# Reordering of tile 1's output projection, residual copy-out, transposes and router matmuls

A Trainium2 kernel in raw Bass, reviewed for correctness before it was run.

## The reference

~~~python
import math
import jax, jax.numpy as jnp
from jax import lax
import numpy as np
D_MODEL = 1024
BATCH = 1
SEQ = 256
DEPTH = 1
D_MIX = D_MODEL
ATT_HEADS = 8
HEAD_DIM = 64
D_ATT = ATT_HEADS * HEAD_DIM
CONV_GROUPS = 8
D_CONV = D_MIX - D_ATT
CONV_WIDTH = 31
Q_BLOCK = 128
N_EXPERTS = 32
TOP_K = 4
D_FF = 1024
SWIGLU_LIMIT = 7.0
SWIGLU_ALPHA = 1.702
RMS_EPS = 1e-6
LN_EPS = 1e-5
MASK_VALUE = -1e30
D_IN = 3 * D_ATT + ATT_HEADS + 2 * D_CONV
kernel_name = "hybrid_fox_conformer_moe_layer"
def rmsnorm(x, g):
    xf = x.astype(jnp.float32)
    y = xf * lax.rsqrt(jnp.mean(xf * xf, axis=-1, keepdims=True) + RMS_EPS)
    return (y * g.astype(jnp.float32)).astype(x.dtype)
def layernorm(x, g, b):
    xf = x.astype(jnp.float32)
    mu = jnp.mean(xf, axis=-1, keepdims=True)
    var = jnp.mean(jnp.square(xf - mu), axis=-1, keepdims=True)
    y = (xf - mu) * lax.rsqrt(var + LN_EPS)
    return (y * g.astype(jnp.float32) + b.astype(jnp.float32)).astype(x.dtype)
def forgetting_attention(q, k, v, log_f):
    B, H, T, Dh = q.shape
    scale = 1.0 / math.sqrt(Dh)
    c = lax.cumsum(log_f, axis=2)
    k_pos = jnp.arange(T)
    n_blocks = T // Q_BLOCK
    def one_block(i):
        start = i * Q_BLOCK
        q_blk = lax.dynamic_slice_in_dim(q, start, Q_BLOCK, axis=2)
        c_blk = lax.dynamic_slice_in_dim(c, start, Q_BLOCK, axis=2)
        s = jnp.einsum('bhqd,bhkd->bhqk', q_blk, k).astype(jnp.float32) * scale
        s = s + c_blk[..., :, None] - c[..., None, :]
        q_pos = start + jnp.arange(Q_BLOCK)
        causal = k_pos[None, :] <= q_pos[:, None]
        s = jnp.where(causal, s, MASK_VALUE)
        p = jax.nn.softmax(s, axis=-1).astype(v.dtype)
        return jnp.einsum('bhqk,bhkd->bhqd', p, v)
    o = lax.map(one_block, jnp.arange(n_blocks))
    o = jnp.transpose(o, (1, 0, 3, 2, 4))
    return o.reshape(B, T, H * Dh)
def conformer_conv(glu_in, w_dw, b_dw, ln_g, ln_b):
    a, g = jnp.split(glu_in, 2, axis=-1)
    u = a * jax.nn.sigmoid(g)
    y = lax.conv_general_dilated(
        u, w_dw[:, None, :], window_strides=(1,),
        padding=[(CONV_WIDTH - 1, 0)],
        dimension_numbers=('NWC', 'WIO', 'NWC'),
        feature_group_count=D_CONV) + b_dw
    y = layernorm(y, ln_g, ln_b)
    return jax.nn.silu(y)
def moe_ffn(x, w_router, b_router, w_gu, b_gu, w_down, b_down):
    logits = (x @ w_router + b_router).astype(jnp.float32)
    top_vals, top_idx = lax.top_k(logits, TOP_K)
    top_w = jax.nn.softmax(top_vals, axis=-1)
    gates = jnp.sum(jax.nn.one_hot(top_idx, N_EXPERTS, dtype=jnp.float32)
                    * top_w[..., None], axis=1).astype(x.dtype)
    def expert(acc, params):
        wgu_e, bgu_e, wd_e, bd_e, gate_e = params
        h = x @ wgu_e + bgu_e
        hg, hu = h[:, :D_FF], h[:, D_FF:]
        hg = jnp.minimum(hg, SWIGLU_LIMIT)
        hu = jnp.clip(hu, -SWIGLU_LIMIT, SWIGLU_LIMIT)
        act = (hu + 1.0) * (hg * jax.nn.sigmoid(SWIGLU_ALPHA * hg))
        y = act @ wd_e + bd_e
        return acc + gate_e[:, None] * y, None
    acc0 = jnp.zeros_like(x)
    out, _ = lax.scan(expert, acc0, (w_gu, b_gu, w_down, b_down, gates.T))
    return out
def setup_inputs(seed: int = 0) -> dict:
    key = jax.random.key(seed)
    ks = jax.random.split(key, 20)
    f32 = jnp.float32
    nrm = lambda k, shape, s: jax.random.normal(k, shape, f32) * s
    return {
        "x": nrm(ks[0], (BATCH, SEQ, D_MODEL), 1.0),
        "norm_mix_g": 1.0 + nrm(ks[1], (D_MODEL,), 0.02),
        "w_in": nrm(ks[2], (D_MODEL, D_IN), D_MODEL ** -0.5),
        "b_f": jax.random.uniform(ks[3], (ATT_HEADS,), f32, 1.0, 5.0),
        "b_glu": nrm(ks[4], (2 * D_CONV,), 0.02),
        "w_dw": nrm(ks[5], (CONV_WIDTH, D_CONV), CONV_WIDTH ** -0.5),
        "b_dw": nrm(ks[6], (D_CONV,), 0.02),
        "ln_g": 1.0 + nrm(ks[7], (D_CONV,), 0.02),
        "ln_b": nrm(ks[8], (D_CONV,), 0.02),
        "w_out": nrm(ks[9], (D_MIX, D_MODEL), D_MIX ** -0.5),
        "norm_ffn_g": 1.0 + nrm(ks[10], (D_MODEL,), 0.02),
        "w_router": nrm(ks[11], (D_MODEL, N_EXPERTS), D_MODEL ** -0.5),
        "b_router": nrm(ks[12], (N_EXPERTS,), 0.01),
        "w_gu": nrm(ks[13], (N_EXPERTS, D_MODEL, 2 * D_FF), D_MODEL ** -0.5),
        "b_gu": nrm(ks[14], (N_EXPERTS, 2 * D_FF), 0.02),
        "w_down": nrm(ks[15], (N_EXPERTS, D_FF, D_MODEL), D_FF ** -0.5),
        "b_down": nrm(ks[16], (N_EXPERTS, D_MODEL), 0.02),
        "norm_final_g": 1.0 + nrm(ks[17], (D_MODEL,), 0.02),
    }
def reference(x, norm_mix_g, w_in, b_f, b_glu, w_dw, b_dw, ln_g, ln_b, w_out,
              norm_ffn_g, w_router, b_router, w_gu, b_gu, w_down, b_down,
              norm_final_g):
    B, T, D = x.shape
    h = x
    for _ in range(DEPTH):
        xn = rmsnorm(h, norm_mix_g)
        proj = xn @ w_in
        o0 = 0
        q = proj[..., o0:o0 + D_ATT]; o0 += D_ATT
        k = proj[..., o0:o0 + D_ATT]; o0 += D_ATT
        v = proj[..., o0:o0 + D_ATT]; o0 += D_ATT
        f_logit = proj[..., o0:o0 + ATT_HEADS]; o0 += ATT_HEADS
        glu_in = proj[..., o0:o0 + 2 * D_CONV] + b_glu
        heads = lambda t: jnp.transpose(t.reshape(B, T, ATT_HEADS, HEAD_DIM), (0, 2, 1, 3))
        log_f = jax.nn.log_sigmoid((f_logit + b_f).astype(jnp.float32))
        log_f = jnp.transpose(log_f, (0, 2, 1))
        att_o = forgetting_attention(heads(q), heads(k), heads(v), log_f)
        conv_o = conformer_conv(glu_in, w_dw, b_dw, ln_g, ln_b)
        mixed = jnp.concatenate([att_o, conv_o], axis=-1)
        h = h + mixed @ w_out
        hn = rmsnorm(h, norm_ffn_g).reshape(B * T, D)
        h = h + moe_ffn(hn, w_router, b_router, w_gu, b_gu, w_down, b_down).reshape(B, T, D)
    return rmsnorm(h, norm_final_g)
_drawn_inputs = setup_inputs
def setup_inputs(seed=0):
    import zlib
    import numpy as np
    out = dict(_drawn_inputs(seed))
    spreads = {}
    factors = {'b_gu': 5.555, 'b_down': 6.379, 'norm_final_g': 2.869}
    for name, (base, spread) in spreads.items():
        noise = np.random.default_rng([zlib.crc32(name.encode()), seed]).standard_normal(out[name].shape)
        drawn = base * np.exp(spread * noise) if base else spread * noise
        out[name] = __import__('jax').numpy.asarray(drawn.astype(out[name].dtype))
    for name, factor in factors.items():
        out[name] = (out[name] * factor).astype(out[name].dtype)
    return out
~~~

## The kernel before

This version failed with a data race:

~~~text
PsumBankConflict: PSUM bank conflict (core 0): DVE READ(resid) and the earlier PE WRITE(resid) both use PSUM bank 3, partitions 0-31, and nothing orders them: the earlier instruction is PE instruction #322 and engine DVE is only synchronized with PE instructions through #318. Two engines may not access one 2048-byte PSUM bank within the same 32-partition quadrant at the same time, reads included and whether or not their bytes overlap (here partitions 0-127 on PE and 0-127 on DVE): the bank is one single-ported RAM per partition and the hardware does not arbitrate. On trn2 the NEFF runs to completion and NRT reports TRAINIUM_NC_ERROR_TYPE_PSUM_COLLISION (NRT_EXEC_COMPLETED_WITH_ERR, code 1004), a colliding read can return corrupted data and a colliding Activation or DVE write is mostly dropped; measured for every pairing of a PE write, an Activation read or write and a DVE read or write in one block, clean across quadrants and across banks. Order the two with a semaphore wait, or put them on different banks. (neuron-cc's scheduler fences such pairs, in a pass concourse does not run; Tile serializes the accesses to each PSUM bank.)
Prior Instruction I-2595 :  PE Matmult out=[dt.float32@resid_set+1538:[[2048, 128], [4, 128], [1, 2]]] in=[dt.float32@ring_set+44546:[[45056, 128], [4, 128], [1, 2]], dt.float32@main_set+7040:[[8192, 128], [1, 128]]] start_tensor_calc=False stop_tensor_calc=False tile_size=(128, 128) tile_position=(0, 0)  update:S[h_done]++1
[cut]
~~~

Parts that the change does not touch are left out, as marked.

~~~python
from contextlib import ExitStack
import concourse.bass as bass
import numpy as np
from concourse import mybir
F32 = mybir.dt.float32
BF16 = mybir.dt.bfloat16
I32 = mybir.dt.int32
U32 = mybir.dt.uint32
ALU = mybir.AluOpType
ACT = mybir.ActivationFunctionType
AX = mybir.AxisListType
P = 128
TOP_K = 4
Q_BLOCK = 128
SWIGLU_LIMIT = 7.0
SWIGLU_ALPHA = 1.702
RMS_EPS = 1e-6
LN_EPS = 1e-5
MASK_VALUE = -1e30
SENTINEL = 3e38
SLOTS = 11
SLOT = 4096
UNIT = 2048
BLOCK = 512
CAP = 64
def hybrid_layer(nc, x, norm_mix_g, w_in, b_f, b_glu, w_dw, b_dw, ln_g, ln_b, w_out, norm_ffn_g,
                 w_router, b_router, w_gu, b_gu, w_down, b_down, norm_final_g, out):
    _, SEQ, D = x.shape
    HEADS = b_f.shape[0]
    D_CONV = b_dw.shape[0]
    D_ATT = D - D_CONV
    DH = D_ATT // HEADS
    TAPS = w_dw.shape[0]
    E = w_router.shape[1]
    D_FF = w_down.shape[1]
    TB = SEQ // P
    KB = D // P
    CB = D_CONV // P
    FB = D_FF // P
    HALF = D // 2
    PAD = TAPS - 1
    SCALE = float(DH) ** -0.5
    assert SEQ == 2 * P == 2 * Q_BLOCK and D == D_FF == 1024 and D_ATT == D_CONV == HALF == 512
    assert DH == 64 and SEQ % CAP == 0 and E <= P
    PIECES = ["glu_a", "glu_g", "q", "k", "v", "out_conv", "out_att"]
    PIECE_COLS = {"q": 0, "k": D_ATT, "v": 2 * D_ATT,
                  "glu_a": 3 * D_ATT + HEADS, "glu_g": 3 * D_ATT + HEADS + D_CONV}
    F_COL = 3 * D_ATT
    PIECE_SLOT = {"glu_a": 2, "glu_g": 3, "q": 4, "k": 5, "v": 6, "out_conv": 9, "out_att": 10}
    UP_UNITS, DOWN_UNITS = KB, FB // 2
    UNITS = UP_UNITS + DOWN_UNITS
    RING = 2 * SLOTS
    UP_GROUP, DOWN_GROUP = 4, 4
    PAIRS = E // 2
    assert E % 2 == 0
    SEQUENCE = [(e, u) for e in range(E - 2) for u in range(UNITS)]
# ... lines 57 to 59 left out
    PLACE = {unit_: n for n, unit_ in enumerate(SEQUENCE)}
    UP_SPARE, DOWN_SPARE, ROW_SPARE = PLACE[0, UP_UNITS - 1], PLACE[0, UNITS - 1], PLACE[1, UNITS - 1]
    SPARES = (UP_SPARE, DOWN_SPARE, ROW_SPARE)
    FIRST_LAP = [n for n in range(RING + len(SPARES)) if n not in SPARES]
    LAP_END = RING + len(SPARES)
    GAIN_PLACE = UNITS * E + UNITS
    SINGLES, FINE_UP_TO, FINE_FROM = (UNITS * 2 + 8, UNITS * 3 + 2), UNITS * 8, UNITS * (E - 2)
# ... lines 67 to 87 left out
    SIZES = load_sizes()
    LOADS = [(sum(SIZES[:k]), size) for k, size in enumerate(SIZES)]
    FIRSTS = {first: k for k, (first, _) in enumerate(LOADS)}
    LOAD_SEMS = 20
# ... lines 92 to 98 left out
    GROUPS = [(0, [0, 1, 2, 3]), (0, [4, 5, 6, 7])] + [(1, [h, h + 1]) for h in range(0, HEADS, 2)]
    with ExitStack() as ctx:
        def sb(name, shape, dt):
            return ctx.enter_context(nc.sbuf_tensor(name, shape, dt))
        def sem(name):
            return ctx.enter_context(nc.semaphore(name))
# ... lines 105 to 131 left out
        ROWS_SLOT, CONV_SLOT, KEYS_SLOT = 1, 7, 8
# ... lines 133 to 144 left out
        conv_y = blocks(10, 2).rearrange("p (c t) -> p c t", c=CB)
        att_y = blocks(12, 2).rearrange("p (c t) -> p c t", c=CB)
        conv_odd = blocks(12, 2).rearrange("p (c t) -> p c t", c=CB)
        early_probs = blocks(12, 2).rearrange("p (b n) -> p b n", b=2)
# ... lines 149 to 153 left out
        lent = sb("lent", [P, 2, BLOCK], F32)
        bgu_rows = sb("bgu_rows", [P, HALF], F32)
        bgu_wide = spare[:, :]
        assert 4 * E == P
# ... lines 158 to 168 left out
        G_MIX, B_A, B_G, B_DW, LN_G, LN_B, G_FFN = 0, 8, 12, 16, 20, 24, 28
# ... lines 170 to 173 left out
        bf_col = sb("bf_col", [HEADS, 1], F32)
        wr_sb = lent[:, 0, 4 * CAP:4 * CAP + KB * E].rearrange("p (k e) -> p k e", k=KB)
        br_row = sb("br_row", [P, E], F32)
        stat = sb("stat", [P, 16], F32)
        amax = lent[:, 1, 456:480].rearrange("p (g n) -> p g n", n=4)
        asum = lent[:, 1, 480:504].rearrange("p (g n) -> p g n", n=4)
        assert len(GROUPS) == 6 and HEADS == 8 and TB * (E + 8 - TOP_K) == 72
        logits = sb("logits", [P, TB, E + 8 - TOP_K], F32)
        others = lent[:, 1, 384:384 + TB * (E + 8 - TOP_K)].rearrange("p (t e) -> p t e", t=TB)
# ... lines 183 to 194 left out
        resid = ctx.enter_context(nc.psum_tensor("resid", [P, TB, D], F32))
        work = ctx.enter_context(nc.psum_tensor("work", [P, 4, 512], F32))
        GATE_BANK, UP_BANK, TURN_BANK, OUT_BANK = range(4)
        S_BANKS, T_BANK, O_BANK = (2, 3, 1, 2, 1, 2), 3, 0
        def act_bank(n):
            return TURN_BANK if isinstance(n, int) and n < E - 1 else GATE_BANK
        x_in = [sem(f"x_in{t}") for t in range(TB)]
        vecs_in, dw_in, wf_in, bf_in = sem("vecs_in"), sem("dw_in"), sem("wf_in"), sem("bf_in")
# ... lines 203 to 209 left out
        BDOWN_EXPERT = 4
# ... lines 211 to 222 left out
        probs_turned, probs_t_ready, att_done, att_copied = sem("probs_turned"), sem("probs_t_ready"), sem("att_done"), sem("att_copied")
        conv_added, h_done, h_copied, h_squared, h_mean, h_root, h_scale = sem("conv_added"), sem("h_done"), sem("h_copied"), sem("h_squared"), sem("h_mean"), sem("h_root"), sem("h_scale")
        h1_copied, h_turned, ht_ready = sem("h1_copied"), sem("h_turned"), sem("ht_ready")
        part_act, part_dve, part_pool, part_last = sem("part_act"), sem("part_dve"), sem("part_pool"), sem("part_last")
        logits_done, route_done, route_copied, part_rest = sem("logits_done"), sem("route_done"), sem("route_copied"), sem("part_rest")
        top_step, top_diff, top_exp, gates_ready = sem("top_step"), sem("top_diff"), sem("top_exp"), sem("gates_ready")
        sentinels_ready, choice_step = sem("sentinels_ready"), sem("choice_step")
        chosen_ready = sem("chosen_ready")
        places_done, gates_turned, gates_t_ready, place_ready, over_ready = sem("places_done"), sem("gates_turned"), sem("gates_t_ready"), sem("place_ready"), sem("over_ready")
        select_ready, gathered, tok_t_ready = sem("select_ready"), sem("gathered"), sem("tok_t_ready")
        weighted_ready, weighted_turned, scatter_ready = sem("weighted_ready"), sem("weighted_turned"), sem("scatter_ready")
        gate_clamped, up_clamped, sig_ready, glu_ready, act_ready = sem("gate_clamped"), sem("up_clamped"), sem("sig_ready"), sem("glu_ready"), sem("act_ready")
        act_turned, act_t_ready, y_ready, scattered = sem("act_turned"), sem("act_t_ready"), sem("y_ready"), sem("scattered")
        y_last, extra_sel_ready, bgu_ready = sem("y_last"), sem("extra_sel_ready"), sem("bgu_ready")
        o_squared, o_mean, o_root, o_scale, result_ready = sem("o_squared"), sem("o_mean"), sem("o_root"), sem("o_scale"), sem("result_ready")
        o_gained, last_ready = sem("o_gained"), sem("last_ready")
        last_half_ready = sem("last_half_ready")
        FIRST = 2
        OPS = TAPS - FIRST + 2
        BANK_OF = {n: (n - 1) % 4 for n in range(1, 10)} | {10: 1, 11: 0}
        LN_BANK = 2
        HALVES = 2 * TB
        HT_BANKS = ((1, 2), (0, 1))
        LOGITS_BANKS, SUM_AT = (3, 2), 256
        TOP_AT = 8 - TOP_K
        H1_CUTS = [slice(0, HALF), slice(HALF, HALF + 2 * P), slice(HALF + 2 * P, D)]
        def piece(name):
            return slot_of_piece(name).rearrange("p (k n) -> p k n", k=4 if name.startswith("out") else KB)
        def chunk(s):
            return ring[:, s * SLOT:(s + 1) * SLOT]
        def slot_of_piece(name):
            return chunk(PIECE_SLOT[name])
        def probs(g):
            return (early_probs if g < 2 else late_probs)[:, g % 2, :]
        def experts_over(eng):
            eng.wait_ge(over_ready, 1)
            return eng.value_load(over_all[0:1, 0:1], min_val=0, max_val=E)
        def extras(eng, one, total):
            with eng.If(total > 0):
                with eng.Fori(0, E) as e:
                    more = eng.value_load(over[0:1, 0, bass.ds(e, 1)], min_val=0, max_val=1)
                    before = eng.value_load(over[0:1, 1, bass.ds(e, 1)], min_val=0, max_val=E)
                    with eng.If(more > 0):
                        with eng.Fori(0, SEQ // CAP - 1) as r:
                            one(e, r + 1, before * (SEQ // CAP - 1) + r)
        block = ctx.enter_context(nc.Block())
        @block.sync
        def _(sp):
            for t in range(TB):
                sp.dma_start(x_sb[:, t, :], x[0, t * P:(t + 1) * P, :]).then_inc(x_in[t], 16)
            at = 0
            for vec, n in ((norm_mix_g, KB), (b_glu, 2 * CB), (b_dw, CB), (ln_g, CB), (ln_b, CB)):
                sp.dma_start(vec_rows[at:at + n, :], vec.rearrange("(a p) -> a p", p=P)).then_inc(vecs_in, 16)
                at += n
            sp.dma_start(gain_rows, norm_ffn_g.rearrange("(m q) -> m q", q=4 * P)).then_inc(vecs_in, 16)
            sp.dma_start(dw_rows, w_dw).then_inc(dw_in, 16)
            for half in range(2):
                for name in PIECES[:2]:
                    c = PIECE_COLS[name] + 256 * half
                    src = w_in[:, c:c + 256].rearrange("(k p) n -> p k n", p=P)
                    sp.dma_start(piece(name)[:, :, 256 * half:256 * half + 256], src).then_inc(glu_in[half][name], 16)
            for name in PIECES[2:]:
                if name.startswith("out"):
                    first = D_ATT if name == "out_conv" else 0
                    src = w_out[first:first + HALF, :].rearrange("(k p) n -> p k n", p=P)
                else:
                    c = PIECE_COLS[name]
                    src = w_in[:, c:c + 512].rearrange("(k p) n -> p k n", p=P)
                sp.dma_start(piece(name), src).then_inc(piece_in[name], 16)
                if name == "q":
                    for h in range(2):
                        sp.dma_start(bgu_wide[2 * E * h:2 * E * (h + 1), :], b_gu.rearrange("e (r n) -> (e r) n", n=D_FF)).then_inc(bgu_in, 16)
            released_slots = {ROWS_SLOT: ((vecs_turned, 1), (taps_turned, 1)),
# ... lines 296 to 298 left out
                        KEYS_SLOT: ((tap_done, CB * OPS), (decay_in, 32), (scores_done, len(GROUPS))),
                        PIECE_SLOT["out_conv"]: ((conv_added, 1),), PIECE_SLOT["out_att"]: ((h_done, 4),)}
            released = {FIRST_LAP[2 * slot]: used for slot, used in released_slots.items()}
            def rows_of(first, size):
# ... lines 303 to 365 left out
        def _(pool):
# ... lines 367 to 403 left out
            pool.wait_ge(part_act, 2)
            nc.gpsimd.tensor_tensor(hn_parts[0][2], hn[0], hn_parts[0][1], ALU.subtract).then_inc(part_pool, 1)
            second = slice(HALF, D)
            pool.wait_ge(h_scale, 2)
            pool.wait_ge(probs_t_ready, len(GROUPS))
            nc.gpsimd.tensor_scalar(scaled_half, hn[1][:, second], stat[:, 15:16], None, ALU.mult).then_inc(part_rest, 1)
            pool.wait_ge(part_rest, 1)
            pool.wait_ge(part_act, 4)
            nc.gpsimd.tensor_tensor(hn[1][:, second], scaled_half, hn_parts[1][0][:, second], ALU.subtract).then_inc(part_rest, 1)
            pool.wait_ge(o_scale, 1)
            for h in range(2):
# ... lines 415 to 418 left out
        def _(act):
# ... lines 420 to 440 left out
            for t in range(TB):
                nc.scalar.activation(resid[:, t, :], x_sb[:, t, :], ACT.Copy).then_inc(x_added, 1)
            act.dma_start(wr_sb[:, :, :].rearrange("p (m b) n -> p m (b n)", b=4), w_router.rearrange("(m p b) n -> p m (b n)", p=P, b=4)).then_inc(router_in, 16)
            act.dma_start(br_row[:, :], b_router.partition_broadcast(P)).then_inc(router_in, 16)
            act.wait_ge(f_done, 1)
# ... lines 446 to 528 left out
            def square_h1(n):
                act.wait_ge(h1_copied, n + 1)
                cut = H1_CUTS[n]
                mean_square(hn[1][:, cut], squares_junk[1][:, cut], (stat[:, 9:10], stat[:, 0:1], stat[:, 2:3])[n], h_squared)
            def copy_route(t):
                act.wait_ge(route_done, t + 1)
                nc.scalar.activation(route_parts[:, t, :], work[:, LOGITS_BANKS[t], 0:P], ACT.Copy).then_inc(route_copied, 1)
            def cast_first_part(t, cut):
                act.wait_ge(h_scale, t + 1)
                nc.scalar.activation(hn_parts[t][0][:, cut], hn[t][:, cut], ACT.Copy, scale=stat[:, 14 + t:15 + t]).then_inc(part_act, 1)
            def cast_second_part(t, cut, rest, rests):
                act.wait_ge(rest, rests)
                nc.scalar.activation(hn_parts[t][1][:, cut], hn[t][:, cut], ACT.Copy).then_inc(part_act, 1)
            whole, halves = slice(0, D), (slice(0, HALF), slice(HALF, D))
            act.wait_ge(h_copied, 1)
# ... lines 544 to 626 left out
        def _(dve):
            V = nc.vector
# ... lines 629 to 686 left out
            for c in range(CB):
                dve.wait_ge(taps_started, 2 * c + 2)
                for j in range(FIRST, TAPS):
# ... lines 690 to 692 left out
                    V.scalar_tensor_tensor(acc, u_pad[:, c, j:j + SEQ], dw_cols[:, c, j:j + 1], acc, ALU.mult, ALU.add)\
                        .then_inc(tap_done, 1)
                    if j == TAPS // 2 and c + 1 < CB:
                        glu(c + 1)
                    if (c, j) == (CB - 1, TAPS - 6):
# ... lines 698 to 731 left out
            dve.wait_ge(ln_step, 3)
            for c in range(CB):
                V.scalar_tensor_tensor(conv_y[:, c, :], conv_y[:, c, :], cols[:, LN_G + c:LN_G + c + 1], ln_s[:, 0, :],
                                       ALU.mult, ALU.mult).then_inc(normed, 1)
            copy_turned(0)
            for c in range(CB):
                dve.wait_ge(swish_sig, c + 1)
                V.scalar_tensor_tensor(conv_y[:, c, :], conv_y[:, c, :], cols[:, LN_B + c:LN_B + c + 1], ln_tmp[:, c, :],
                                       ALU.add, ALU.mult).then_inc(conv_ready, 1)
            row_max(2)
            copy_turned(1)
            for g in range(3, len(GROUPS) + 2):
                if g < len(GROUPS):
                    row_max(g)
                if g <= len(GROUPS):
                    normalise(g - 1)
                if g > 3:
                    copy_turned(g - 2)
            steps = [0]
            def then(ins):
                steps[0] += 1
                ins.then_inc(top_step, 1)
                dve.wait_ge(top_step, steps[0])
            dve.wait_ge(router_in, 32)
            def copy_h_turned(t, g):
                dve.wait_ge(h_turned, 2 * t + g + 1)
                V.tensor_tensor(h_t[t][:, 4 * g:4 * g + 4, :], work[:, HT_BANKS[t][g], :].rearrange("p (k t) -> p k t", k=4),
                                cols[:, G_FFN + 4 * g:G_FFN + 4 * g + 4].unsqueeze(2).to_broadcast([P, 4, P]),
                                ALU.mult).then_inc(ht_ready, 1)
            def less_first_part(t, cut, casts):
                dve.wait_ge(part_act, casts)
                V.scalar_tensor_tensor(hn[t][:, cut], hn[t][:, cut], stat[:, 14 + t:15 + t], hn_parts[t][0][:, cut],
                                       ALU.mult, ALU.subtract).then_inc(part_dve, 1)
            def third_part(t, cut, casts):
                dve.wait_ge(part_act, casts)
                V.tensor_tensor(hn_parts[t][2][:, cut], hn[t][:, cut], hn_parts[t][1][:, cut], ALU.subtract).then_inc(part_last, 1)
            whole, halves = slice(0, D), (slice(0, HALF), slice(HALF, D))
            def scale_logits(t):
                dve.wait_ge(logits_done, t + 1)
                V.scalar_tensor_tensor(logits[:, t, 0:E], work[:, LOGITS_BANKS[t], SUM_AT:SUM_AT + E], stat[:, 14 + t:15 + t], br_row[:, :],
                                       ALU.mult, ALU.add).then_inc(choice_step, 1)
            def find_largest(t, scaled):
                dve.wait_ge(choice_step, scaled)
                V.max(out=top8[:, t, :], in_=logits[:, t, :]).then_inc(choice_step, 1)
            def strike_largest(t, found):
                dve.wait_ge(choice_step, found)
                V.match_replace(out=others[:, t, :], in_to_replace=top8[:, t, :], in_values=logits[:, t, :], imm_value=-SENTINEL)\
                    .then_inc(choice_step, 1)
            def choose():
                dve.wait_ge(sentinels_ready, 1)
                scale_logits(0)
                find_largest(0, 1)
                scale_logits(1)
                strike_largest(0, 2)
                find_largest(1, 3)
                strike_largest(1, 5)
                dve.wait_ge(choice_step, 6)
                V.tensor_tensor(chosen_b[:, :, :], others[:, :, 0:E], logits[:, :, 0:E], ALU.not_equal).then_inc(chosen_ready, 1)
                less_first_part(1, halves[0], 3)
                dve.wait_ge(chosen_ready, 1)
            def neighbours(view):
                return view.rearrange("p (m j b) -> p m b j", j=P, b=4)
            def interleaved(view):
                return view.rearrange("p (m b j) -> p m b j", j=P, b=4)
            dve.wait_ge(h_done, 1)
            V.tensor_copy(interleaved(hn[0]), neighbours(resid[:, 0, :])).then_inc(h_copied, 1)
            copy_h_turned(0, 0)
            copy_h_turned(0, 1)
            inv_rms(0, stat[:, 8:9], (stat[:, 10:11], stat[:, 12:13]), stat[:, 14:15], h_squared, h_mean, h_root, h_scale)
            less_first_part(0, whole, 1)
            dve.wait_ge(h_done, 2)
            V.tensor_copy(interleaved(hn[1][:, halves[0]]), neighbours(resid[:, 1, halves[0]])).then_inc(h1_copied, 1)
            def copy_quarter(q):
                dve.wait_ge(h_done, 3 + q)
                V.tensor_copy(hn[1][:, H1_CUTS[1 + q]].rearrange("p (b j) -> p b j", j=P),
                              resid[:, 1, HALF:D].rearrange("p (j b) -> p b j", b=4)[:, 2 * q:2 * q + 2, :]).then_inc(h1_copied, 1)
            copy_quarter(0)
            dve.wait_ge(h_squared, 2)
            V.tensor_scalar(stat[:, 1:2], stat[:, 9:10], 1.0 / D, RMS_EPS, ALU.mult, ALU.add).then_inc(h_mean, 1)
            dve.wait_ge(h_mean, 2)
            dve.wait_ge(h_squared, 3)
            V.tensor_scalar(stat[:, 3:4], stat[:, 0:1], 1.0 / D, stat[:, 1:2], ALU.mult, ALU.add).then_inc(h_mean, 1)
            copy_quarter(1)
            copy_h_turned(1, 0)
            dve.wait_ge(h_mean, 3)
            dve.wait_ge(h_squared, 4)
            V.tensor_scalar(stat[:, 11:12], stat[:, 2:3], 1.0 / D, stat[:, 3:4], ALU.mult, ALU.add).then_inc(h_mean, 1)
            copy_h_turned(1, 1)
            dve.wait_ge(h_root, 2)
            V.reciprocal(stat[:, 15:16], stat[:, 13:14]).then_inc(h_scale, 1)
            dve.wait_ge(route_done, 2)
            V.tensor_copy(route_parts[:, 1, :], work[:, LOGITS_BANKS[1], 0:P]).then_inc(route_copied, 1)
            dve.wait_ge(h_scale, 2)
            choose()
            dve.wait_ge(places_done, 1)
            V.tensor_tensor(place[:, :, 0:E], work[:, TURN_BANK, 0:TB * E].rearrange("p (t e) -> p t e", t=TB), chosen_b[:, :, :],
                            ALU.mult).then_inc(place_ready, 1)
            dve.wait_ge(place_ready, 1)
            def select_tokens(e, r, g):
                dve.wait_ge(gathered, g)
                for t in range(TB):
                    done = V.tensor_scalar(select[:, t, :], count[:, bass.ds(r * CAP, CAP)], place[:, t, bass.ds(e, 1)], None,
                                           ALU.is_equal)
                done.then_inc(select_ready, 1)
            def weigh_tokens(e, r, parity, turned_before):
                if turned_before is not None:
                    dve.wait_ge(weighted_turned, turned_before)
                for t in range(TB):
                    done = V.tensor_scalar(weighted[:, t, parity * CAP:(parity + 1) * CAP], count[:, bass.ds(r * CAP, CAP)],
                                           place[:, t, bass.ds(e, 1)], gates[:, t, bass.ds(e, 1)], ALU.is_equal, ALU.mult)
                done.then_inc(weighted_ready, 1)
            def expert_pass(n, used):
# ... lines 844 to 851 left out
                V.scalar_tensor_tensor(gate_h.rearrange("p (b j) -> p j b", b=4), up_h.rearrange("p (j b) -> p j b", b=4), 1.0,
                                       sig_h.rearrange("p (j b) -> p j b", b=4), ALU.add, ALU.mult).then_inc(act_ready, 1)
            def copy_tokens(g, rows=slice(0, KB)):
                dve.wait_ge(gathered, g + 1)
                V.tensor_tensor(tok_t[:, rows, :], work[:, OUT_BANK, :].rearrange("p (k c) -> p k c", k=KB)[:, rows, :],
                                cols[:, G_FFN + rows.start:G_FFN + rows.stop].unsqueeze(2).to_broadcast([P, rows.stop - rows.start, CAP]),
                                ALU.mult).then_inc(tok_t_ready, 1)
            select_tokens(0, 0, 0)
            dve.wait_ge(part_rest, 2)
            third_part(1, halves[0], 5)
            third_part(1, halves[1], 6)
            V.tensor_tensor(weights[:, :, :], logits[:, :, 0:E], top8[:, :, TOP_AT:TOP_AT + 1].to_broadcast([P, TB, E]), ALU.subtract)\
                .then_inc(top_diff, 1)
            copy_tokens(0, slice(0, KB // 2))
            copy_tokens(0, slice(KB // 2, KB))
            dve.wait_ge(top_exp, 1)
            then(V.tensor_tensor(weights[:, :, :], weights[:, :, :], chosen_b[:, :, :], ALU.mult))
# ... lines 869 to 906 left out
            def gained(t, h):
                half = slice(h * HALF, (h + 1) * HALF)
                dve.wait_ge(o_squared, 2 * t + h + 1)
                V.tensor_tensor(result[:, t, half], resid[:, t, half], final_gain[:, half], ALU.mult).then_inc(o_gained, 1)
            for t in range(TB):
                gained(t, 0)
# ... lines 913 to 921 left out
                if t == TB - 1:
                    dve.wait_ge(o_gained, 2 * t + 1)
                    V.tensor_scalar(result[:, t, 0:HALF], result[:, t, 0:HALF], stat[:, 10 + t:11 + t], None, ALU.mult).then_inc(last_ready, 1)
        @block.tensor
        def _(pe):
            def mm(out_, lhsT, rhs, start, stop):
                return nc.tensor.matmul(out_, lhsT, rhs, start=start, stop=stop, skip_group_check=True)
            def keep_warm(n, out_):
# ... lines 930 to 974 left out
            def add_f_parts():
                pe.wait_ge(f_sum_ready, 1)
                pe.wait_ge(f_copied, 1)
                mm(work[0:HEADS, 0, 0:SEQ], f_sum[:, :], f_parts, True, True).then_inc(proj_done, 1)
            for c in range(CB):
                if c == 2:
# ... lines 981 to 998 left out
            def channel_mean(at):
                return mm(work[:, LN_BANK, at:at + SEQ], mean_w[:, :], channel_sum, True, True)
            def values(n, blocks):
                for kb in blocks:
                    last = mm(work[:, BANK_OF[n], :], xn_t[:, kb, (n - 10) * P:(n - 9) * P], piece("v")[:, kb, :], kb == 0, kb == KB - 1)
                return last
            def scores(g):
# ... lines 1006 to 1010 left out
                for n, h in enumerate(heads):
                    mm(work[:, bank, n * w:n * w + keys], q_aug[:, h, qb * P:(qb + 1) * P], k_aug[:, h, 0:keys], True, False)
                    last = mm(work[:, bank, n * w + qb * P:n * w + keys], ident_b[:, :], causal[:, :], False, True)
                last.then_inc(scores_done, 1)
            def turn(g):
# ... lines 1016 to 1023 left out
            def weigh_values(g):
# ... lines 1025 to 1031 left out
                for h in heads:
                    to = work[DH * (h % 2):DH * (h % 2) + DH, O_BANK, (h // 2) * P:(h // 2 + 1) * P]
                    for s in range(qb + 1):
                        last = mm(to, v_sb[:, s, h * DH:(h + 1) * DH], probs_t[:, g % 2, b * P:(b + 1) * P], s == 0, s == qb)
                        b += 1
                last.then_inc(att_done, 1)
            def project(name, t, h, blocks=range(4)):
                for kb in blocks:
                    last = mm(resid[:, t, h * HALF:(h + 1) * HALF],
                              (conv_y if name == "out_conv" else att_y)[:, kb, t * P:(t + 1) * P],
                              piece(name)[:, kb, h * HALF:(h + 1) * HALF], False, False)
                return last
            arrived("v")
# ... lines 1045 to 1055 left out
            channel_mean(0).then_inc(mean_done, 1)
            values(10, range(5, KB)).then_inc(proj_done, 1)
            values(11, range(0, 3))
            pe.wait_ge(squares_summed, 1)
            channel_mean(SEQ).then_inc(var_done, 1)
            values(11, range(3, KB)).then_inc(proj_done, 1)
            turn(0)
            pe.wait_ge(proj_copied, 10)
# ... lines 1064 to 1071 left out
            pe.wait_ge(conv_ready, 2)
            project("out_conv", 0, 0, range(0, 2))
            pe.wait_ge(conv_ready, CB)
            fill = [("out_conv", 0, 1), ("out_att", 0, 0), ("out_att", 0, 1), ("out_conv", 1, 0), ("out_conv", 1, 1)]
            arrived("out_att")
            def fill_in(count_):
                for _ in range(count_):
                    name, t, h = fill.pop(0)
                    if (name, t, h) == ("out_att", 0, 0):
                        pe.wait_ge(att_copied, 1)
                    last = project(name, t, h)
                    if (name, t, h) == ("out_att", 0, 1):
                        last.then_inc(h_done, 1)
                    if (name, t, h) == ("out_conv", 1, 1):
                        last.then_inc(conv_added, 1)
            project("out_conv", 0, 0, range(2, 4))
            turn(2)
            scores(4)
            fill_in(1)
            weigh_values(2)
            turn(3)
            scores(5)
            fill_in(1)
            weigh_values(3)
            turn(4)
            fill_in(1)
            weigh_values(4)
            turn(5)
            fill_in(1)
            weigh_values(5)
            def turn_h(t, g):
                if t == 0:
                    pe.wait_ge(h_copied, 1)
                    pe.wait_ge(exp_done, len(GROUPS))
                else:
                    pe.wait_ge(h1_copied, 1)
                    pe.wait_ge(ht_ready, 2)
                for j in range(4):
                    if (t, g) == (1, 1) and j % 2 == 0:
                        pe.wait_ge(h1_copied, 2 + j // 2)
                    last = nc.tensor.transpose(work[:, HT_BANKS[t][g], j * P:(j + 1) * P], hn[t][:, (4 * g + j) * P:(4 * g + j + 1) * P],
                                               ident[:, :])
                last.then_inc(h_turned, 1)
            def route(t, blocks):
                for kb in blocks:
                    i = kb % 4
                    last = mm(work[E * i:E * (i + 1), LOGITS_BANKS[t], 0:P], wr_sb[:, kb, :], h_t[t][:, kb, :], kb < 4, kb >= 4)
                return last
            def add_routes(t):
                pe.wait_ge(route_copied, t + 1)
                mm(work[:, LOGITS_BANKS[t], SUM_AT:SUM_AT + E], route_parts[:, t, :], tile_sum, True, True).then_inc(logits_done, 1)
            def project_quarter(q):
                for kb in range(4):
                    last = mm(resid[:, 1, HALF:D].rearrange("p (j b) -> p j b", b=4)[:, :, 2 * q:2 * q + 2], att_y[:, kb, P:2 * P],
                              piece("out_att")[:, kb, HALF:D].rearrange("p (j b) -> p j b", b=4)[:, :, 2 * q:2 * q + 2], False, False)
                last.then_inc(h_done, 1)
            turn_h(0, 0)
            turn_h(0, 1)
            fill_in(1)
            pe.wait_ge(att_copied, 2)
            project("out_att", 1, 0).then_inc(h_done, 1)
            project_quarter(0)
            project_quarter(1)
            turn_h(1, 0)
            turn_h(1, 1)
            pe.wait_ge(router_in, 32)
            pe.wait_ge(probs_t_ready, len(GROUPS))
            route(0, range(0, KB)).then_inc(route_done, 1)
            pe.wait_ge(ht_ready, 3)
            route(1, range(0, KB // 2))
            pe.wait_ge(ht_ready, 4)
            route(1, range(KB // 2, KB)).then_inc(route_done, 1)
            add_routes(0)
            add_routes(1)
            def bias(e, banks=(GATE_BANK, UP_BANK)):
                for bank in banks:
                    for h in range(2):
                        row = 2 * E * h + 2 * e + bank
                        mm(work[CAP * h:CAP * (h + 1), bank, :], ident[:, row:row + 1].to_broadcast([P, CAP]), bgu_rows[:, :], True, False)
            pe.wait_ge(bgu_ready, 2)
            bias(0, (GATE_BANK,))
            pe.wait_ge(chosen_ready, 1)
            for t in range(TB):
                for s in range(t + 1):
                    mm(work[:, TURN_BANK, t * E:(t + 1) * E], (upto if s == t else ones_b)[:, :], chosen_b[:, s, :], s == 0, s == t)
            for s in range(TB):
                last = mm(work[0:1, TURN_BANK, TB * E:TB * E + E], ones_b[:, 0:1], chosen_b[:, s, :], s == 0, s == TB - 1)
            last.then_inc(places_done, 1)
            bias(0, (UP_BANK,))
            def gather(g):
                pe.wait_ge(select_ready, g + 1)
                for kb in range(KB):
                    for n in range(3 * TB):
                        last = mm(work[:, OUT_BANK, kb * CAP:(kb + 1) * CAP], hn_parts[n // 3][n % 3][:, kb * P:(kb + 1) * P],
                                  select[:, n // 3, :], n == 0, n == 3 * TB - 1)
                last.then_inc(gathered, 1)
# ... lines 1168 to 1173 left out
            def add_bdown():
                pe.wait_ge(bdown_in, 16)
                pe.wait_ge(gates_t_ready, 1)
                for t in range(TB):
                    for h in range(2):
                        mm(resid[:, t, h * HALF:(h + 1) * HALF], gates_t[:, t * P:(t + 1) * P], bdown_sb[:, h * HALF:(h + 1) * HALF], False, False)
            def scatter(buffer, t, h, rows=P):
                mm(resid[:, t, h * HALF:(h + 1) * HALF], scatter_sb[buffer][0:rows, t * P:(t + 1) * P], y_sb[buffer][h][0:rows, :],
                   False, False).then_inc(scattered, 1)
            def turn_weights():
                for t in range(TB):
# ... lines 1185 to 1192 left out
            def extra_bias(e, o):
                pe.wait_ge(extra_sel_ready, o + 1)
                for bank in (GATE_BANK, UP_BANK):
                    mm(work[:, bank, :], extra_sel[:, bank, :, :].rearrange("p h c -> p (h c)"), bgu_rows[:, :], True, False)
            def up(g, e, o=None):
                if not (isinstance(g, int) and g == 0):
                    pe.wait_ge(tok_t_ready, g + 2)
                for kb in range(KB):
                    if isinstance(g, int) and g == 0 and kb % (KB // 2) == 0:
                        pe.wait_ge(tok_t_ready, 1 + kb // (KB // 2))
                    n = PLACE[e, kb]
                    arrived_unit(n, o)
                    for bank in (GATE_BANK, UP_BANK):
                        for h in range(2):
                            columns_ = up_spare[bank] if n == UP_SPARE else unit(unit_at(n))[:, bank * D_FF:(bank + 1) * D_FF]
                            w = columns_.rearrange("p (j h b) -> p h j b", h=2, b=4)[:, h, :, :]
                            to = work[CAP * h:CAP * (h + 1), bank, :].rearrange("p (j b) -> p j b", b=4)
                            last = mm(to, tok_t[:, kb, :], w, False, kb == KB - 1)
                    last.then_inc(units_used, 1)
            def turn_act(n):
# ... lines 1213 to 1216 left out
            def down(g, e, o=None, between=None):
                pe.wait_ge(act_t_ready, g + 1)
                is_last = e == E - 1
                for u in range(DOWN_UNITS):
                    if u == DOWN_UNITS // 2 and between is not None:
                        between()
                    n = PLACE[e, UP_UNITS + u]
                    arrived_unit(n, o)
                    for b in range(2):
# ... lines 1226 to 1233 left out
                        for h in range(2):
                            last = mm(work[CAP * h:CAP * (h + 1), UP_BANK if is_last else OUT_BANK, :], lhsT, row[:, h * HALF:(h + 1) * HALF],
                                      f == 0, f == FB - 1)
                    last.then_inc(units_used, 1)
# ... lines 1238 to 1314 left out
_INS = ["x", "norm_mix_g", "w_in", "b_f", "b_glu", "w_dw", "b_dw", "ln_g", "ln_b", "w_out", "norm_ffn_g",
        "w_router", "b_router", "w_gu", "b_gu", "w_down", "b_down", "norm_final_g"]
def kernel(**inputs):
# ... lines 1318 to 1321 left out
    for name in _INS:
        a = np.ascontiguousarray(inputs[name])
        arrays[f"in_{name}"] = a
        args.append(nc.dram_tensor(f"in_{name}", a.shape, mybir.dt.from_np(a.dtype), kind="ExternalInput").ap())
    result = nc.dram_tensor("result", inputs["x"].shape, F32, kind="ExternalOutput").ap()
# ... lines 1327 to 1329 left out
~~~

## The change

The attention half of the output projection for tile 1 is reordered so that the Vector engine can start copying the residual while TensorE is still projecting. The bank holding columns 0 to 511 is projected in two column groups, and the whole projection of the other bank runs between them. The first group is copied out while TensorE works in the other bank, and TensorE waits for that copy before it returns. The square cuts, transposes, turned copies and router accumulation for tile 1 follow the new order of arrival.

~~~diff
--- before.py
+++ after.py
@@ -244,9 +244,9 @@
         HALVES = 2 * TB
         HT_BANKS = ((1, 2), (0, 1))
         LOGITS_BANKS, SUM_AT = (3, 2), 256
         TOP_AT = 8 - TOP_K
-        H1_CUTS = [slice(0, HALF), slice(HALF, HALF + 2 * P), slice(HALF + 2 * P, D)]
+        H1_CUTS = [slice(0, 2 * P), slice(HALF, D), slice(2 * P, HALF)]
         def piece(name):
             return slot_of_piece(name).rearrange("p (k n) -> p k n", k=4 if name.startswith("out") else KB)
         def chunk(s):
             return ring[:, s * SLOT:(s + 1) * SLOT]
@@ -752,10 +752,10 @@
                 steps[0] += 1
                 ins.then_inc(top_step, 1)
                 dve.wait_ge(top_step, steps[0])
             dve.wait_ge(router_in, 32)
-            def copy_h_turned(t, g):
-                dve.wait_ge(h_turned, 2 * t + g + 1)
+            def copy_h_turned(t, g, turned):
+                dve.wait_ge(h_turned, turned)
                 V.tensor_tensor(h_t[t][:, 4 * g:4 * g + 4, :], work[:, HT_BANKS[t][g], :].rearrange("p (k t) -> p k t", k=4),
                                 cols[:, G_FFN + 4 * g:G_FFN + 4 * g + 4].unsqueeze(2).to_broadcast([P, 4, P]),
                                 ALU.mult).then_inc(ht_ready, 1)
             def less_first_part(t, cut, casts):
@@ -794,30 +794,30 @@
             def interleaved(view):
                 return view.rearrange("p (m b j) -> p m b j", j=P, b=4)
             dve.wait_ge(h_done, 1)
             V.tensor_copy(interleaved(hn[0]), neighbours(resid[:, 0, :])).then_inc(h_copied, 1)
-            copy_h_turned(0, 0)
-            copy_h_turned(0, 1)
+            copy_h_turned(0, 0, 1)
+            copy_h_turned(0, 1, 2)
             inv_rms(0, stat[:, 8:9], (stat[:, 10:11], stat[:, 12:13]), stat[:, 14:15], h_squared, h_mean, h_root, h_scale)
             less_first_part(0, whole, 1)
-            dve.wait_ge(h_done, 2)
-            V.tensor_copy(interleaved(hn[1][:, halves[0]]), neighbours(resid[:, 1, halves[0]])).then_inc(h1_copied, 1)
             def copy_quarter(q):
-                dve.wait_ge(h_done, 3 + q)
-                V.tensor_copy(hn[1][:, H1_CUTS[1 + q]].rearrange("p (b j) -> p b j", j=P),
-                              resid[:, 1, HALF:D].rearrange("p (j b) -> p b j", b=4)[:, 2 * q:2 * q + 2, :]).then_inc(h1_copied, 1)
+                dve.wait_ge(h_done, 2 + 2 * q)
+                V.tensor_copy(hn[1][:, H1_CUTS[2 * q]].rearrange("p (b j) -> p b j", j=P),
+                              resid[:, 1, 0:HALF].rearrange("p (j b) -> p b j", b=4)[:, 2 * q:2 * q + 2, :]).then_inc(h1_copied, 1)
             copy_quarter(0)
             dve.wait_ge(h_squared, 2)
             V.tensor_scalar(stat[:, 1:2], stat[:, 9:10], 1.0 / D, RMS_EPS, ALU.mult, ALU.add).then_inc(h_mean, 1)
+            dve.wait_ge(h_done, 3)
+            V.tensor_copy(interleaved(hn[1][:, halves[1]]), neighbours(resid[:, 1, halves[1]])).then_inc(h1_copied, 1)
             dve.wait_ge(h_mean, 2)
             dve.wait_ge(h_squared, 3)
             V.tensor_scalar(stat[:, 3:4], stat[:, 0:1], 1.0 / D, stat[:, 1:2], ALU.mult, ALU.add).then_inc(h_mean, 1)
             copy_quarter(1)
-            copy_h_turned(1, 0)
+            copy_h_turned(1, 1, 3)
             dve.wait_ge(h_mean, 3)
             dve.wait_ge(h_squared, 4)
             V.tensor_scalar(stat[:, 11:12], stat[:, 2:3], 1.0 / D, stat[:, 3:4], ALU.mult, ALU.add).then_inc(h_mean, 1)
-            copy_h_turned(1, 1)
+            copy_h_turned(1, 0, 4)
             dve.wait_ge(h_root, 2)
             V.reciprocal(stat[:, 15:16], stat[:, 13:14]).then_inc(h_scale, 1)
             dve.wait_ge(route_done, 2)
             V.tensor_copy(route_parts[:, 1, :], work[:, LOGITS_BANKS[1], 0:P]).then_inc(route_copied, 1)
@@ -1103,45 +1103,46 @@
                 if t == 0:
                     pe.wait_ge(h_copied, 1)
                     pe.wait_ge(exp_done, len(GROUPS))
                 else:
-                    pe.wait_ge(h1_copied, 1)
+                    pe.wait_ge(h1_copied, 2)
                     pe.wait_ge(ht_ready, 2)
                 for j in range(4):
-                    if (t, g) == (1, 1) and j % 2 == 0:
-                        pe.wait_ge(h1_copied, 2 + j // 2)
+                    if (t, g, j) == (1, 0, 2):
+                        pe.wait_ge(h1_copied, 3)
                     last = nc.tensor.transpose(work[:, HT_BANKS[t][g], j * P:(j + 1) * P], hn[t][:, (4 * g + j) * P:(4 * g + j + 1) * P],
                                                ident[:, :])
                 last.then_inc(h_turned, 1)
             def route(t, blocks):
                 for kb in blocks:
                     i = kb % 4
-                    last = mm(work[E * i:E * (i + 1), LOGITS_BANKS[t], 0:P], wr_sb[:, kb, :], h_t[t][:, kb, :], kb < 4, kb >= 4)
+                    last = mm(work[E * i:E * (i + 1), LOGITS_BANKS[t], 0:P], wr_sb[:, kb, :], h_t[t][:, kb, :], (kb < 4) == (t == 0), (kb < 4) == (t == 1))
                 return last
             def add_routes(t):
                 pe.wait_ge(route_copied, t + 1)
                 mm(work[:, LOGITS_BANKS[t], SUM_AT:SUM_AT + E], route_parts[:, t, :], tile_sum, True, True).then_inc(logits_done, 1)
             def project_quarter(q):
                 for kb in range(4):
-                    last = mm(resid[:, 1, HALF:D].rearrange("p (j b) -> p j b", b=4)[:, :, 2 * q:2 * q + 2], att_y[:, kb, P:2 * P],
-                              piece("out_att")[:, kb, HALF:D].rearrange("p (j b) -> p j b", b=4)[:, :, 2 * q:2 * q + 2], False, False)
+                    last = mm(resid[:, 1, 0:HALF].rearrange("p (j b) -> p j b", b=4)[:, :, 2 * q:2 * q + 2], att_y[:, kb, P:2 * P],
+                              piece("out_att")[:, kb, 0:HALF].rearrange("p (j b) -> p j b", b=4)[:, :, 2 * q:2 * q + 2], False, False)
                 last.then_inc(h_done, 1)
             turn_h(0, 0)
             turn_h(0, 1)
             fill_in(1)
             pe.wait_ge(att_copied, 2)
-            project("out_att", 1, 0).then_inc(h_done, 1)
             project_quarter(0)
+            project("out_att", 1, 1).then_inc(h_done, 1)
+            pe.wait_ge(h1_copied, 1)
             project_quarter(1)
+            turn_h(1, 1)
             turn_h(1, 0)
-            turn_h(1, 1)
             pe.wait_ge(router_in, 32)
             pe.wait_ge(probs_t_ready, len(GROUPS))
             route(0, range(0, KB)).then_inc(route_done, 1)
             pe.wait_ge(ht_ready, 3)
-            route(1, range(0, KB // 2))
+            route(1, range(KB // 2, KB))
             pe.wait_ge(ht_ready, 4)
-            route(1, range(KB // 2, KB)).then_inc(route_done, 1)
+            route(1, range(0, KB // 2)).then_inc(route_done, 1)
             add_routes(0)
             add_routes(1)
             def bias(e, banks=(GATE_BANK, UP_BANK)):
                 for bank in banks:
~~~

## The check

The check is the build for the chip, then a run in the instruction-level simulator with its race detector on. The run must end, and the outputs must be finite and agree with the reference within bounds. The ways it can end:

A. it passes
B. a data race: two accesses to the same memory (SBUF, PSUM or DRAM) that nothing orders, a PSUM bank conflict among them
C. a semaphore race: a wait that different increments can meet, or an increment or clear that is not ordered with a wait and can change what the wait sees
D. deadlock or hang: instructions wait on each other for ever, whether the build finds the cycle, the simulator stops, or the run times out
E. NaN or inf turns up in an output or on the way
F. wrong values: finite, but they differ from the reference by more than the check allows
G. a read of memory that was never written or still holds another tile's data, or an access out of bounds
H. the build refuses the kernel: no space, an operand or instruction that the hardware rules do not allow, or a check of the builder such as low-precision accumulation
I. the chip stops the program with an error

## The review, before the run

**PSUM banks of `resid`.** `resid` is [P, 2, 1024] fp32, so tile 1 uses bank 2 (columns 0–511) and bank 3 (512–1023). The Trainium skill's PSUM page says two engines may not be in one bank and quadrant at once, even at disjoint columns.
- `project_quarter(0)` writes bank 2 and raises `h_done` to 2. `copy_quarter(0)` waits `2 + 2 * q` = 2 and reads bank 2.
- Meanwhile TensorE runs `project("out_att", 1, 1)`, which touches only bank 3.
- `pe.wait_ge(h1_copied, 1)` stands before `project_quarter(1)`, so the return to bank 2 follows the read.
- The half copy waits `h_done` 3 and reads bank 3 while TensorE can only be in bank 2. `copy_quarter(1)` waits for 4.

This closes the reported conflict.

**Counts.**
- `h_done` goes 1 (`out_att` 0,1), 2, 3, 4, all from TensorE in program order. The `out_att` ring slot is still released at 4, after its last reader.
- `h1_copied` goes 1 (columns 0–255), 2 (512–1023), 3 (256–511). `H1_CUTS` has the same order, so `square_h1(n)` reads what was just written and the cuts cover 1024 columns once.
- `h_mean` and `h_squared` still reach 4, in the old order.

**Transposes.**
- `turn_h(1, 1)` waits `h1_copied` 2 and writes work bank 1. Its tile 0 reader is covered by `ht_ready` 2.
- `turn_h(1, 0)` writes work bank 0, takes j = 0, 1 from the first quarter and waits for 3 at j = 2.
- `copy_h_turned(1, 1, 3)` and `copy_h_turned(1, 0, 4)` match the new `h_turned` order and read a bank that TensorE is not writing.

**Router accumulation.** For t = 0, start is kb < 4 and stop is kb ≥ 4, as before. For t = 1, start is kb ≥ 4 and stop is kb < 4. The calls run 4–7, then 0–3, so each 32-row quadrant is started once and added to once. `ht_ready` 3 now means `h_t[1][:, 4:8]`, which is what the first call reads.

**Layout.** Output, weights and copy all use `0:HALF` with the same `(j b)` split. Quarter q lands at `hn[1][256q + 128b' + j]` with b = 2q + b', equal to the `interleaved`/`neighbours` mapping. Shapes agree.

**Deadlock.**
- The new TensorE wait needs `copy_quarter(0)`. That needs `h_done` 2 and the tile 0 chain (`h_turned` 2, `h_root`, `part_act` 1), none of which depends on later TensorE work in the visible code.
- The half copy sits behind `h_squared` 2, which needs only `h1_copied` 1.

**Later writes to `hn[1]`.** The in-place updates on the Vector engine and Pool follow `h_turned` 4 and `h_scale` 2, so all transposes and squares are finished.

**SBUF reuse, the place of least trust.**
- `hn[1][:, 512:1024]` and `squares_junk[1][:, 512:1024]` can now be written while `project_quarter(1)` still reads `att_y` (blocks 12 and 13). Columns 768–1023 previously waited for `h_done` 4.
- The allocations of `hn` and `squares_junk` are not shown. The lower halves were already written with `att_y` live. The views that are shown sit on block pairs (10–11, 12–13), so an overlap of the upper half alone is unlikely.
- If `squares_junk[1]` lies on `h_t[1]`, the order still holds: columns 512–1023 are overwritten after `h_squared` 3 and columns 0–511 after 4.

**Second doubt, not touched by the change.** `route_copied` is raised by ScalarE in `copy_route` and by the Vector engine for tile 1, and `add_routes(0)` waits for 1. It is sound if ScalarE copies tile 0's route before the root that raises `h_root` to 2, because the Vector engine waits on that root. That call is hidden. The earlier run stopped before reaching it.

**Numerics.** The grouping of the square sums changes in rounding. The router adds two terms per element, in swapped order.

Chances: A 77, B 8, C 6, D 3, E 1, F 2, G 1, H 1, I 1.

Forecast: A

## The result

The version failed with a semaphore race.

~~~text
SemaphoreRace: DVE (I-1470) increments semaphore 215:route_copied from 1 to 2 and is not ordered after PE (I-2631)'s wait for it >= 1, which can be met by Activation (I-658) (incremented it to 1) and also by this update: on hardware the wait may pass after either.
~~~

## The repair

A later version passed the same check. Against the failing version:

~~~diff
--- before.py
+++ after.py
@@ -218,19 +218,19 @@
         proj_done, proj_copied, u_ready = sem("proj_done"), sem("proj_copied"), sem("u_ready")
         taps_started, tap_done, fg_step, decay_exp, decay_ready = sem("taps_started"), sem("tap_done"), sem("fg_step"), sem("decay_exp"), sem("decay_ready")
         mean_done, centred, squared, squares_summed, var_done, var_ready, root_ready = sem("mean_done"), sem("centred"), sem("squared"), sem("squares_summed"), sem("var_done"), sem("var_ready"), sem("root_ready")
         ln_step, normed, swish_sig, conv_ready = sem("ln_step"), sem("normed"), sem("swish_sig"), sem("conv_ready")
         scores_done, max_step, max_ready, exp_done, sum_step, probs_ready = sem("scores_done"), sem("max_step"), sem("max_ready"), sem("exp_done"), sem("sum_step"), sem("probs_ready")
         probs_turned, probs_t_ready, att_done, att_copied = sem("probs_turned"), sem("probs_t_ready"), sem("att_done"), sem("att_copied")
         conv_added, h_done, h_copied, h_squared, h_mean, h_root, h_scale = sem("conv_added"), sem("h_done"), sem("h_copied"), sem("h_squared"), sem("h_mean"), sem("h_root"), sem("h_scale")
         h1_copied, h_turned, ht_ready = sem("h1_copied"), sem("h_turned"), sem("ht_ready")
         part_act, part_dve, part_pool, part_last = sem("part_act"), sem("part_dve"), sem("part_pool"), sem("part_last")
-        logits_done, route_done, route_copied, part_rest = sem("logits_done"), sem("route_done"), sem("route_copied"), sem("part_rest")
+        logits_done, route_done, route_copied, part_rest = sem("logits_done"), sem("route_done"), [sem(f"route_copied{t}") for t in range(TB)], sem("part_rest")
         top_step, top_diff, top_exp, gates_ready = sem("top_step"), sem("top_diff"), sem("top_exp"), sem("gates_ready")
         sentinels_ready, choice_step = sem("sentinels_ready"), sem("choice_step")
         chosen_ready = sem("chosen_ready")
         places_done, gates_turned, gates_t_ready, place_ready, over_ready = sem("places_done"), sem("gates_turned"), sem("gates_t_ready"), sem("place_ready"), sem("over_ready")
         select_ready, gathered, tok_t_ready = sem("select_ready"), sem("gathered"), sem("tok_t_ready")
         weighted_ready, weighted_turned, scatter_ready = sem("weighted_ready"), sem("weighted_turned"), sem("scatter_ready")
         gate_clamped, up_clamped, sig_ready, glu_ready, act_ready = sem("gate_clamped"), sem("up_clamped"), sem("sig_ready"), sem("glu_ready"), sem("act_ready")
         act_turned, act_t_ready, y_ready, scattered = sem("act_turned"), sem("act_t_ready"), sem("y_ready"), sem("scattered")
         y_last, extra_sel_ready, bgu_ready = sem("y_last"), sem("extra_sel_ready"), sem("bgu_ready")
@@ -526,19 +526,19 @@
             def root_h(t):
                 act.wait_ge(h_mean, 1 if t == 0 else 4)
                 nc.scalar.activation(stat[:, 12 + t:13 + t], stat[:, 10 + t:11 + t], ACT.Sqrt).then_inc(h_root, 1)
             def square_h1(n):
                 act.wait_ge(h1_copied, n + 1)
                 cut = H1_CUTS[n]
                 mean_square(hn[1][:, cut], squares_junk[1][:, cut], (stat[:, 9:10], stat[:, 0:1], stat[:, 2:3])[n], h_squared)
             def copy_route(t):
                 act.wait_ge(route_done, t + 1)
-                nc.scalar.activation(route_parts[:, t, :], work[:, LOGITS_BANKS[t], 0:P], ACT.Copy).then_inc(route_copied, 1)
+                nc.scalar.activation(route_parts[:, t, :], work[:, LOGITS_BANKS[t], 0:P], ACT.Copy).then_inc(route_copied[t], 1)
             def cast_first_part(t, cut):
                 act.wait_ge(h_scale, t + 1)
                 nc.scalar.activation(hn_parts[t][0][:, cut], hn[t][:, cut], ACT.Copy, scale=stat[:, 14 + t:15 + t]).then_inc(part_act, 1)
             def cast_second_part(t, cut, rest, rests):
                 act.wait_ge(rest, rests)
                 nc.scalar.activation(hn_parts[t][1][:, cut], hn[t][:, cut], ACT.Copy).then_inc(part_act, 1)
             whole, halves = slice(0, D), (slice(0, HALF), slice(HALF, D))
             act.wait_ge(h_copied, 1)
             act.wait_ge(conv_ready, CB)
@@ -814,19 +814,19 @@
             copy_quarter(1)
             copy_h_turned(1, 1, 3)
             dve.wait_ge(h_mean, 3)
             dve.wait_ge(h_squared, 4)
             V.tensor_scalar(stat[:, 11:12], stat[:, 2:3], 1.0 / D, stat[:, 3:4], ALU.mult, ALU.add).then_inc(h_mean, 1)
             copy_h_turned(1, 0, 4)
             dve.wait_ge(h_root, 2)
             V.reciprocal(stat[:, 15:16], stat[:, 13:14]).then_inc(h_scale, 1)
             dve.wait_ge(route_done, 2)
-            V.tensor_copy(route_parts[:, 1, :], work[:, LOGITS_BANKS[1], 0:P]).then_inc(route_copied, 1)
+            V.tensor_copy(route_parts[:, 1, :], work[:, LOGITS_BANKS[1], 0:P]).then_inc(route_copied[1], 1)
             dve.wait_ge(h_scale, 2)
             choose()
             dve.wait_ge(places_done, 1)
             V.tensor_tensor(place[:, :, 0:E], work[:, TURN_BANK, 0:TB * E].rearrange("p (t e) -> p t e", t=TB), chosen_b[:, :, :],
                             ALU.mult).then_inc(place_ready, 1)
             dve.wait_ge(place_ready, 1)
             def select_tokens(e, r, g):
                 dve.wait_ge(gathered, g)
                 for t in range(TB):
@@ -1112,19 +1112,19 @@
                     last = nc.tensor.transpose(work[:, HT_BANKS[t][g], j * P:(j + 1) * P], hn[t][:, (4 * g + j) * P:(4 * g + j + 1) * P],
                                                ident[:, :])
                 last.then_inc(h_turned, 1)
             def route(t, blocks):
                 for kb in blocks:
                     i = kb % 4
                     last = mm(work[E * i:E * (i + 1), LOGITS_BANKS[t], 0:P], wr_sb[:, kb, :], h_t[t][:, kb, :], (kb < 4) == (t == 0), (kb < 4) == (t == 1))
                 return last
             def add_routes(t):
-                pe.wait_ge(route_copied, t + 1)
+                pe.wait_ge(route_copied[t], 1)
                 mm(work[:, LOGITS_BANKS[t], SUM_AT:SUM_AT + E], route_parts[:, t, :], tile_sum, True, True).then_inc(logits_done, 1)
             def project_quarter(q):
                 for kb in range(4):
                     last = mm(resid[:, 1, 0:HALF].rearrange("p (j b) -> p j b", b=4)[:, :, 2 * q:2 * q + 2], att_y[:, kb, P:2 * P],
                               piece("out_att")[:, kb, 0:HALF].rearrange("p (j b) -> p j b", b=4)[:, :, 2 * q:2 * q + 2], False, False)
                 last.then_inc(h_done, 1)
             turn_h(0, 0)
             turn_h(0, 1)
             fill_in(1)
~~~

## Why

The fault is one semaphore with two producers on different engines and a wait that does not say which of them it needs.

- ScalarE, in `copy_route(t)`: `nc.scalar.activation(route_parts[:, t, :], work[:, LOGITS_BANKS[t], 0:P], ACT.Copy).then_inc(route_copied, 1)`. For tile 0 it waits for `route_done` 1.
- The Vector engine, for tile 1: `V.tensor_copy(route_parts[:, 1, :], work[:, LOGITS_BANKS[1], 0:P]).then_inc(route_copied, 1)`. It waits for `route_done` 2.
- TensorE, in `add_routes(t)`: `pe.wait_ge(route_copied, t + 1)`. `add_routes(0)` waits for 1 and then reads `route_parts[:, 0, :]`, which is ScalarE's product.

The order on TensorE is `route(0)`, which raises `route_done` to 1, then both halves of `route(1)`, the second of which raises it to 2, then `add_routes(0)`. Both copies can therefore be released before TensorE passes its wait for 1.

The Vector engine's increment comes after `route_done` 2 and after everything earlier on that engine, such as the wait for `h_root` 2. Nothing there follows from `add_routes(0)`. The first Vector wait that does is `dve.wait_ge(logits_done, t + 1)` in `scale_logits`, and `choose()` calls it only after the copy.

In this run ScalarE took the count to 1 and the Vector engine took it from 1 to 2. The second step is not ordered after TensorE's wait for 1, and the check takes the wait as one that either increment can meet. That is what the message states. The wait in `add_routes(1)` for 2 needs both increments and is not the one reported.

The change does not contain this fault. None of the three lines is altered by its diff, and the version before had the same structure: two copies, the same two gates and the same waits. That run stopped at the `resid` bank conflict, which lies earlier in TensorE's code than `add_routes`. The `resid` conflict was not reported again, and the next fault in the code came up.

The repair makes `route_copied` a list, `[sem(f"route_copied{t}") for t in range(TB)]`. `copy_route` raises `route_copied[t]`, the Vector copy raises `route_copied[1]`, and `add_routes` uses `pe.wait_ge(route_copied[t], 1)`. Each wait can now be met only by the copy that produced the data it guards, so this is a cure and not a way round the check. All four changed lines belong to it, nothing else was changed, and the repaired version passed.

The ScalarE lines that call `copy_route(0)` and the root for tile 1 are left out. If the copy comes before the root that raises `h_root` to 2, the Vector engine's wait on that root places its increment after ScalarE's, and the wait for 1 could not pass on the wrong copy. If it comes after, it could. The message says that the wait may pass after either, so the order in which the increments came in this run was not forced.

## On a chip

It could do harm if nothing forces ScalarE's copy to come first: `add_routes(0)` could read `route_parts[:, 0, :]` before it is written, and its write to `work` bank 3 could meet ScalarE's read of the same bank, which the Trainium skill's PSUM page says raises a collision error and can corrupt the read. If hidden ScalarE lines did force that order, the values would be right. This rests on the code and that page; no chip run is shown.

## The review in hindsight

The review found the pair. Its "Second doubt" names both engines that raise `route_copied` and the wait for 1 in `add_routes(0)`. It still gave C a chance of 6 and forecast a pass.

The step left unchecked is "It is sound if ScalarE copies tile 0's route before the root that raises `h_root` to 2". That asks whether the two increments are ordered with each other, which would keep the data right. The message says that the wait for 1 can be met by either increment, so this condition did not hold.

The printed lines show that the second increment is not ordered after that wait. The Vector copy waits for `route_done` 2, raised just before TensorE reaches `add_routes(0)`, and no earlier Vector wait that is printed is on `logits_done`, which `add_routes(0)` raises. So the soundness of the wait rested on the hidden call.

The review also noted that "The earlier run stopped before reaching it". It did not draw the consequence that an untouched line which the earlier run had not tested deserved more weight. Its account of the banks of `resid` agrees with the result, since that conflict was not reported again.

## What to carry to other kernels

When two engines raise one semaphore and a wait takes a value below the total, check that each later increment is ordered after that wait or after the increments that the wait counts. If it is not, give each producer its own semaphore, as the repair did with `route_copied[t]`. When a run stopped at an early fault, code behind that point is untested by that run, so review it as closely as the changed lines.
